# A change to a kernel

A Trainium2 kernel in Tile. Each change is traced through the code before it is run; then its result is given, and at the end why.

## The inputs

From the reference program:

~~~python
D_MODEL = 2048
BATCH = 1
SEQ = 512
DEPTH = 1
DEC_BATCH = 1
DEC_SEQ = 64
PAST_LEN = 128
CHUNK = 64
MIX_W = D_MODEL
ATT_W = MIX_W // 2
SSM_W = MIX_W // 4
POOL_W = MIX_W - ATT_W - SSM_W
N_HEADS = 16
HEAD_DIM = ATT_W // N_HEADS
N_PREV_CHUNKS = 8
PREV_ROWS = N_PREV_CHUNKS * CHUNK
BAND_ROWS = PREV_ROWS + CHUNK
REL_CLIP = 256
SSM_GC = 16
SSM_GROUPS = SSM_W // SSM_GC
SSM_STATE = 64
DT_MIN = 1e-3
DT_MAX = 1e-1
POOL_WINDOWS = (2, 4, 8, 16)
POOL_GROUP_W = POOL_W // len(POOL_WINDOWS)
POOL_HIST = max(POOL_WINDOWS) - 1
IN_COLS = 4 * ATT_W + 2 * SSM_W + 2 * POOL_W
IN_SPLITS = (ATT_W, 2 * ATT_W, 3 * ATT_W, 4 * ATT_W, 4 * ATT_W + SSM_W,
             4 * ATT_W + 2 * SSM_W, 4 * ATT_W + 2 * SSM_W + POOL_W)
EPS = 1e-6
NEG_INF = -1e30
kernel_name = 'hymba_streaming_encoder_step'
~~~

The reference program's inputs, by name, type and shape:

~~~text
x_prompt: float32 [1, 512, 2048]
x_sample: float32 [1, 64, 2048]
c_prompt: float32 [1, 2048]
c_sample: float32 [1, 2048]
cache_k: float32 [1, 1, 128, 16, 64]
cache_v: float32 [1, 1, 128, 16, 64]
state_ssm_re: float32 [1, 1, 32, 64]
state_ssm_im: float32 [1, 1, 32, 64]
state_pool: float32 [1, 1, 15, 512]
norm_g: float32 [1, 2048]
w_ada: float32 [1, 2048, 6144]
b_ada: float32 [1, 6144]
w_in: float32 [1, 2048, 6144]
rel_bias: float32 [1, 16, 513]
ssm_a_re: float32 [1, 32, 64]
ssm_a_im: float32 [1, 32, 64]
ssm_log_dt: float32 [1, 32]
ssm_b_re: float32 [1, 32, 64, 16]
ssm_b_im: float32 [1, 32, 64, 16]
ssm_c_re: float32 [1, 32, 16, 64]
ssm_c_im: float32 [1, 32, 16, 64]
ssm_d: float32 [1, 32, 16]
w_glu: float32 [1, 512, 1024]
b_glu: float32 [1, 1024]
w_pool: float32 [1, 4, 128, 128]
pool_scale: float32 [1, 512]
branch_norm_g: float32 [1, 2048]
w_out: float32 [1, 2048, 2048]
final_norm_g: float32 [2048]
~~~

## The kernel

This version passes the check below. Parts that the changes do not touch are left out, as marked.

~~~python
import math
from contextlib import ExitStack
import concourse.bass as bass
import concourse.tile as tile
from concourse import mybir
from concourse._compat import with_exitstack
from concourse.masks import make_identity
F32 = mybir.dt.float32
F32R = mybir.dt.float32r
I32 = mybir.dt.int32
AF = mybir.ActivationFunctionType
ALU = mybir.AluOpType
PSUM = bass.MemoryType.PSUM
D = 2048
NP = 512
NS = 64
NT = NP + NS
KT = D // 128
HC = NT // 2
NH = 16
EPS = 1e-6
MAGIC = 12582912.0
EXTW = 639
PW = 15 + NP + 15 + NS
WR = 3
WLOAD = 2
WAHEAD = 2
ADA2 = 3
S5_SPREAD = 231
PRE = 2
F1CUT = ((6,), (0,), (1, 2, 3, 4, 5))
MANUAL = 0
GT = (15, 11)
DISCN = 3
HELD = 3
LASTORD = (4, 0, 1, 2, 3)
LASTENG = ("PE", "DVE", "Activation")
WARM = (0, 4, 3, 0, 4)
PSN = 100
W1POS = (2, 2)
SPLIT0 = 1
ORDERED = ("PE", "SP", "DVE", "Activation")
@with_exitstack
def kernel_body(ctx, tc, xp, xs, xT, cT, wada_ss, wada_g, bsh, bsc, bgate, ng, wf1, wrest,
                                   ext, ckT, cv, sprm, sbr, sbi, scr, sci, sh0, sd, wglu, bglu,
                                   spool, wpool, pscale, gbr, wout, gfin,
                                   y_p, y_s, k_o, v_op, v_os, ssm_o, pool_o):
    nc = tc.nc
    V, A, G, PE, SY = nc.vector, nc.scalar, nc.gpsimd, nc.tensor, nc.sync
    const = ctx.enter_context(tc.tile_pool(name="const", bufs=1))
    ckp = ctx.enter_context(tc.tile_pool(name="ckp", bufs=14))
    wp = ctx.enter_context(tc.tile_pool(name="wp", bufs=3))
    def ck(name, dt=F32, shape=(128, 4, NT)):
        return ckp.tile(list(shape), dt, tag="ck", name=name)
    def mul(o, a, b):
        V.tensor_tensor(o, a, b, op=ALU.mult)
    def add(o, a, b):
        V.tensor_tensor(o, a, b, op=ALU.add)
    def sub(o, a, b):
        V.tensor_tensor(o, a, b, op=ALU.subtract)
    def ts(o, a, s1_, s2_, op0, op1):
        V.tensor_scalar(o, a, s1_, s2_, op0=op0, op1=op1)
    def stt(o, a, s, b, op0, op1):
        V.scalar_tensor_tensor(o, in0=a, scalar=s, in1=b, op0=op0, op1=op1)
    ident = const.tile([128, 128], F32, name="ident")
    make_identity(nc, ident)
    onesr = const.tile([128, 128], F32R, name="onesr")
    V.tensor_scalar(onesr, ident, 0.0, 1.0, op0=ALU.mult, op1=ALU.add)
    ones = onesr.bitcast(F32)
    scT = const.tile([128, KT, 2], F32, name="scT")
    cTt = const.tile([128, KT, 2], F32, name="cTt")
    A.dma_start(cTt, cT)
    A.activation(scT, cTt, AF.Silu)
    pre = const.tile([128, 1], F32, name="pre")
    A.activation(pre, scT[:, 0, 0:1], AF.Sqrt, scale=0.0)
    xc = [ck(f"xc{c}") for c in range(4)]
    for n in range(8):
        SY.dma_start(xc[n // 2][:, 2 * (n % 2):2 * (n % 2) + 2], xT[n])
    prm = const.tile([128, 4, KT], F32, name="prm")
    SY.dma_start(prm[:, 0], bsh)
    SY.dma_start(prm[:, 1], bsc)
    SY.dma_start(prm[:, 2], ng)
    SY.dma_start(prm[:, 3], gbr)
    ssqa = const.tile([128, NT], F32, name="ssqa")
    def rms_inv(pool, ssq, n, bias, hbias, shape, tag):
        v = pool.tile(shape, F32, tag=tag + "v", name="v")
        s = pool.tile(shape, F32, tag=tag + "s", name="s")
        ts(v, ssq, -0.5 / n, hbias, ALU.mult, ALU.add)
        if bias is None:
            A.activation(s, v, AF.Sqrt, scale=-2.0)
        else:
            A.activation(s, ssq, AF.Sqrt, scale=1.0 / n, bias=bias)
        r = pool.tile(shape, F32, tag=tag + "r", name="r")
# ... lines 94 to 99 left out
    pp = psctx.enter_context(tc.tile_pool(name="pp", bufs=2, space=PSUM))
    pm = psctx.enter_context(tc.tile_pool(name="pm", bufs=4, space=PSUM))
    def mtile(name, shape=(128, 512)):
        return pm.tile(list(shape), F32, tag="m", name=name)
# ... lines 104 to 109 left out
    def w_load():
        n = wstate[0]
        t = wp.tile([128, 1024], F32, tag="wr", name="w", bufs=WR)
        src = wsrc[n]
        SY.dma_start(t.rearrange("p (a b) -> p a b", a=src.shape[1]), src)
        wraw[n] = t
        wstate[0] += 1
    def w_split():
        n = wstate[1]
        while wstate[0] <= n:
            w_load()
        t = wraw.pop(n)
        wh = wp.tile([128, 1024], F32R, tag="wh", name="wh")
        A.copy(wh, t)
        wl = wp.tile([128, 1024], F32R, tag="wl", name="wl")
        sub(wl, t, wh.bitcast(F32))
        wsplit[n] = (wh, wl)
        wstate[1] += 1
    def w_next(a):
        n = wstate[2]
        wstate[2] += 1
        while wstate[0] < min(n + 1 + WLOAD, len(wsrc)):
            w_load()
        while wstate[1] < min(n + 1 + WAHEAD, len(wsrc)):
            w_split()
        return [t.rearrange("p (a b) -> p a b", a=a) for t in wsplit.pop(n)]
    hh, hl = [], []
    st = ExitStack()
    sp = st.enter_context(tc.tile_pool(name="sp", bufs=4))
    s1 = st.enter_context(tc.tile_pool(name="s1", bufs=2))
    sc = s1.tile([128, KT, 32], F32, name="sc", bufs=1)
    G.memset(sc, 0.0)
    V.tensor_copy(sc[:, :, 0:2], scT)
    adat = {}
    w1t = {}
    w3 = []
    def load_w1(b):
        if b % 3 == 0:
            w3.append(ck("w3", F32, (128, 3, 768)))
        w = w3[-1][:, b % 3]
        SY.dma_start(w, wf1[b])
        w1t[b] = w
    def load_ada(b):
        for half in range(2):
            if b % 3 == 2:
                a = ck("adac", F32, (128, 8, 256))
            else:
                a = sp.tile([128, 8, 256], F32, tag="ada", name="ada")
            if half == W1POS[b > 0]:
                load_w1(b)
            SY.dma_start(a, wada_ss[b, :, 8 * half:8 * half + 8])
            adat[b, half] = a
        if W1POS[b > 0] == 2:
            load_w1(b)
    m4s = {}
    sm = const.tile([128, 3, 16], F32, name="sm")
    h0 = const.tile([128, 2, 16], F32, name="h0")
    d4 = const.tile([128, 4], F32, name="d4")
    eye4 = const.tile([128, 32], F32, name="eye4")
    V.tensor_reduce(out=eye4, in_=ident.rearrange("p (g t) -> p t g", g=4), op=ALU.add, axis=mybir.AxisListType.X)
    bg = const.tile([128, 8], F32, name="bg")
    tmp = const.tile([128, 24, 16], F32, name="tmp")
    ki = const.tile([128, 16], I32, name="ki")
    pwr = const.tile([128, 16, 5], F32, name="pwr")
    pwi = const.tile([128, 16, 5], F32, name="pwi")
    wr_ = const.tile([128, 16, 4], F32, name="wr_")
    wi_ = const.tile([128, 16, 4], F32, name="wi_")
    hfin = const.tile([128, 4, 16], F32, name="hfin")
    T = [tmp[:, i] for i in range(24)]
    def ssm_load():
        SY.dma_start(sm, sprm)
        SY.dma_start(h0, sh0)
        SY.dma_start(d4, sd)
        SY.dma_start(bg, bglu)
    def vexp(o, x, k, r):
        ts(r, x, -87.3, 88.7, ALU.max, ALU.min)
        ts(k, r, 1.4426950408889634, MAGIC, ALU.mult, ALU.add)
        V.tensor_scalar(k, k, -MAGIC, None, op0=ALU.add)
        yield
        stt(r, k, -0.693359375, r, ALU.mult, ALU.add)
        stt(r, k, 2.12194440e-4, r, ALU.mult, ALU.add)
        cf = [1.0 / math.factorial(i) for i in range(7, 0, -1)]
        V.tensor_scalar(o, r, cf[0], None, op0=ALU.mult)
        for i_, cc in enumerate(cf[1:]):
            stt(o, o, cc, r, ALU.add, ALU.mult)
            if i_ % 3 == 1:
                yield
        ts(ki, k, 127.0, 8388608.0, ALU.add, ALU.mult)
        stt(o, o, 1.0, ki.bitcast(F32), ALU.add, ALU.mult)
        yield
    def cmul(o_r, o_i, a_r, a_i, b_r, b_i, t1, t2, neg_im=False):
        mul(t1, a_r, b_r)
        mul(t2, a_i, b_i)
        sub(o_r, t1, t2)
        mul(t1, a_r, b_i)
        mul(t2, a_i, b_r)
        if neg_im:
            stt(o_i, t1, -1.0, t2, ALU.mult, ALU.subtract)
        else:
            add(o_i, t1, t2)
# ... lines 210 to 212 left out
    def disc():
# ... lines 214 to 217 left out
        mul(ang, ai, dt_)
        ts(k0_, ang, 0.15915494309189535, MAGIC, ALU.mult, ALU.add)
        V.tensor_scalar(k0_, k0_, -MAGIC, None, op0=ALU.add)
        yield
        stt(r0, k0_, -6.28125, ang, ALU.mult, ALU.add)
        stt(r0, k0_, -0.0019350051879882812, r0, ALU.mult, ALU.add)
        stt(r0, k0_, -3.0199159819840997e-07, r0, ALU.mult, ALU.add)
        yield
        V.tensor_scalar(r0, r0, 0.5, None, op0=ALU.mult)
        mul(r2, r0, r0)
        cf = [(-1.0) ** i / math.factorial(2 * i + 1) for i in range(7, -1, -1)]
        V.tensor_scalar(sh, r2, cf[0], None, op0=ALU.mult)
        yield
        for i_, cc in enumerate(cf[1:-1]):
# ... lines 232 to 235 left out
        cf = [(-1.0) ** i / math.factorial(2 * i) for i in range(8, -1, -1)]
        V.tensor_scalar(ch_, r2, cf[0], None, op0=ALU.mult)
        for i_, cc in enumerate(cf[1:-1]):
            stt(ch_, ch_, cc, r2, ALU.add, ALU.mult)
            if i_ % 3 == 2:
                yield
        V.tensor_scalar(ch_, ch_, 1.0, None, op0=ALU.add)
        yield
        stt(sn_, sh, 2.0, ch_, ALU.mult, ALU.mult)
        mul(cs_, sh, sh)
        ts(cs_, cs_, -2.0, 1.0, ALU.mult, ALU.add)
        yield
        V.memset(pwr[:, :, 0], 1.0)
        V.memset(pwi[:, :, 0], 0.0)
        mul(pwr[:, :, 1], mag, cs_)
        yield
        mul(pwi[:, :, 1], mag, sn_)
        for i in range(2, 5):
            cmul(pwr[:, :, i], pwi[:, :, i], pwr[:, :, i - 1], pwi[:, :, i - 1], pwr[:, :, 1], pwi[:, :, 1], t1, t2)
            yield
        cmul(e2r, e2i, cs_, sn_, cs_, sn_, t1, t2)
        yield
        cmul(e4r, e4i, e2r, e2i, e2r, e2i, t1, t2)
        yield
        mul(t1, mag, mag)
        mul(rho, t1, t1)
        mul(t1, ar, ar)
        yield
        mul(t2, ai, ai)
        add(den, t1, t2)
        V.reciprocal(den, den)
        yield
        V.tensor_scalar(nr, pwr[:, :, 1], -1.0, None, op0=ALU.add)
        ni = pwi[:, :, 1]
        mul(t1, nr, ar)
        mul(t2, ni, ai)
        yield
        add(t1, t1, t2)
        mul(cor, t1, den)
        mul(t1, ni, ar)
        yield
        mul(t2, nr, ai)
        sub(t1, t1, t2)
        mul(coi, t1, den)
        yield
        for s in range(4):
            cmul(wr_[:, :, s], wi_[:, :, s], pwr[:, :, 3 - s], pwi[:, :, 3 - s], cor, coi, t1, t2)
            yield
    first = ExitStack()
    first.enter_context(tc.manual_schedule(engines={getattr(mybir.EngineType, e) for e in ORDERED}))
    pas = {}
    def ada_mm(b, half):
        if half == 0:
            pas[b] = mtile("pa")
        pa = pas[b]
        for k in range(8 * half, 8 * half + 8):
            g = k % 4
            PE.matmul(pa[32 * g:32 * g + 32, 0:256], sc[:, k], adat[b, k // 8][:, k % 8], start=(k < 4),
                      stop=(k >= KT - 4))
    def ada_sel(b):
        pa = pas.pop(b)
        S = s1.tile([128, 256], F32, tag="S", name="S", bufs=1)
        A.copy(S, pa[:, 0:256])
        for z in range(2):
            PE.transpose(pa[:, 256 + 128 * z:384 + 128 * z], S[:, 128 * z:128 * z + 128], ident)
        m4 = s1.tile([128, 4], F32, tag="m4", name="m4", bufs=4)
        V.tensor_reduce(out=m4.rearrange("p (z t) -> p z t", z=2), op=ALU.add, axis=mybir.AxisListType.X,
                        in_=pa[:, 256:512].rearrange("p (z g t) -> p z t g", z=2, g=4)[:, :, 0:2])
        V.tensor_scalar(m4[:, 0:2], m4[:, 0:2], prm[:, 0, b:b + 1], None, op0=ALU.add)
        ts(m4[:, 2:4], m4[:, 2:4], prm[:, 1, b:b + 1], prm[:, 2, b:b + 1], ALU.add, ALU.mult)
        m4s[b] = m4
    for b in range(PRE):
        load_ada(b)
    warm = pp.tile([128, 2, 512], F32, tag="pj", name="warm")
    def fill(n):
        for _ in range(WARM[n]):
            PE.matmul(warm[:, 0, 0:128], ident, ones, start=True, stop=True)
    pss = mtile("pss", (128, 5, PSN))
    ends = (3, 7, 11, 13, 15)
    for n in range(16):
        xv = xc[n // 4][:, n % 4]
        if n == 0 or n - 1 in ends:
            acc = wp.tile([128, NT], F32, tag="wr" if n >= 12 else "wh", name="acc")
            A.activation(acc, xv, AF.Square)
            continue
        sq = wp.tile([128, NT], F32, tag="wl", name="sq")
        A.activation(sq, xv, AF.Square)
        add(acc, acc, sq)
        if n not in ends:
            continue
        fill(min(n // 4, 3) if n < 15 else 0)
        for t in range(5):
            t0 = 128 * t if t < 4 else NT - 128
            PE.matmul(pss[:, t], acc[:, t0:t0 + 128], ones[:, 0:PSN], start=n == 3 and t == 0, stop=n == 15,
                      skip_group_check=True)
    V.tensor_scalar(prm[:, 1], prm[:, 1], 1.0, None, op0=ALU.add)
    ada_mm(0, 0)
    wsp = {}
    def split_w(b):
        w = w1t.pop(b)
        wh = wp.tile([128, 768], F32R, tag="wh", name="w1h")
        A.copy(wh, w)
        wl = wp.tile([128, 768], F32R, tag="wl", name="w1l")
        sub(wl, w, wh.bitcast(F32))
        wsp[b] = w, wh, wl
    r = rms_inv(s1, pss[:, :, 0], D, None, -0.5 * EPS, [128, 5], "n")
    rb = pp.tile([128, 2, 512], F32, tag="pj", name="rb")
    rstdx = s1.tile([128, NT], F32, tag="rstdx", name="rstdx", bufs=1)
    for t in range(5):
        rt = r[:, t:t + 1].to_broadcast([128, 128])
        if t < 4:
            PE.matmul(rb[:, 0, 128 * t:128 * t + 128], rt, ident, start=True, stop=True)
        else:
            PE.matmul(rb[:, 1, 0:64], rt, ident[:, 64:128], start=True, stop=True)
    ada_mm(0, 1)
    mul(xc[0][:, 0, 0:NP], xc[0][:, 0, 0:NP], rb[:, 0])
    mul(xc[0][:, 0, NP:NT], xc[0][:, 0, NP:NT], rb[:, 1, 0:64])
    ada_sel(0)
    split_w(0)
    fill(4)
    fA = pp.tile([128, 2, 512], F32, tag="pj", name="fA")
    fB = pp.tile([128, 2, 512], F32, tag="pj", name="fB")
# ... lines 358 to 362 left out
    def modulate(b):
        m4 = m4s.pop(b)
        c, i = divmod(b, 4)
        if i == 0:
            hh.append(ck(f"hh{c}", F32R))
            hl.append(ck(f"hl{c}", F32R))
        xv = xc[c][:, i]
        hs = s1.tile([128, 64], F32, tag="hs", name="hs", bufs=3)
        parts = [(0, slice(0, NP)), (1, slice(NP, NT))]
        if b == 0:
            for t, tk in parts:
                A.activation(hh[c][:, i, tk], xv[:, tk], AF.Identity, scale=m4[:, 2 + t:3 + t], bias=m4[:, t:t + 1])
            A.copy(rstdx[:, 0:NP], rb[:, 0])
            A.copy(rstdx[:, NP:NT], rb[:, 1, 0:64])
            ts(hs, xv[:, NP:NT], m4[:, 3:4], m4[:, 1:2], ALU.mult, ALU.add)
            ts(xv[:, 0:NP], xv[:, 0:NP], m4[:, 2:3], m4[:, 0:1], ALU.mult, ALU.add)
            sub(hl[c][:, i, 0:NP], xv[:, 0:NP], hh[c][:, i, 0:NP].bitcast(F32))
            sub(hl[c][:, i, NP:NT], hs, hh[c][:, i, NP:NT].bitcast(F32))
            blk[b] = *wsp.pop(b), hs
            return
        for t, tk in parts[::-1] if b == 1 else parts:
            stt(xv[:, tk], xv[:, tk], m4[:, 2 + t:3 + t], rstdx[:, tk], ALU.mult, ALU.mult)
            if t:
                V.tensor_scalar(hs, xv[:, NP:NT], m4[:, 1:2], None, op0=ALU.add)
        for t, tk in parts:
            A.activation(hh[c][:, i, tk], xv[:, tk], AF.Identity, bias=m4[:, t:t + 1])
        for t, tk in ((0, slice(0, NP)), (1, slice(NP, NT))):
            stt(hl[c][:, i, tk], xv[:, tk], m4[:, t:t + 1], hh[c][:, i, tk].bitcast(F32), ALU.add, ALU.subtract)
        w, wh, wl = wsp.pop(b)
        blk[b] = w, wh, wl, hs
    def first_tiles(b, fs):
        w, wh, wl, hs = blk[b]
        c, i = divmod(b, 4)
        f0, l0 = b == 0, b == KT - 1
        for f in fs:
            if f < 6:
                wsl = slice(128 * f, 128 * f + 128)
                PE.matmul(f1p[f], wh[:, wsl], hh[c][:, i, 0:NP], start=f0, stop=False)
                PE.matmul(f1p[f], wl[:, wsl], hh[c][:, i, 0:NP], start=False, stop=False)
                PE.matmul(f1p[f], wh[:, wsl], hl[c][:, i, 0:NP], start=False, stop=l0)
            else:
                for g in range(4):
                    PE.matmul(fS[32 * g:32 * g + 32], hs[:, 32 * (g // 2):32 * (g // 2) + 32],
                              w[:, 384 * (g % 2):384 * (g % 2) + 384], start=f0, stop=l0, skip_group_check=True)
    def first_block():
        w, wh, wl, hs = blk[0]
        for n, (ws, xs_) in enumerate(((wh, hh), (wl, hh), (wh, hl))):
            for f in range(6):
                PE.matmul(f1p[f], ws[:, 128 * f:128 * f + 128], xs_[0][:, 0, 0:NP], start=n == 0, stop=False)
                if n == 1 and f == 2:
                    ada_sel(1)
                    modulate(1)
            if n == 0:
                first_tiles(0, (6,))
                ada_mm(1, 0)
                ada_mm(1, 1)
    modulate(0)
    dg_ = disc()
    for b in range(KT):
        if b + PRE < KT:
            load_ada(b + PRE)
        if b + 1 < KT:
            split_w(b + 1)
        if b == KT - 2:
            for n in range(3):
                w_load()
        if b == 0:
            first_block()
            ssm_load()
            continue
        first_tiles(b, F1CUT[0])
        if b + 1 < KT:
            ada_mm(b + 1, 0)
            ada_mm(b + 1, 1)
        first_tiles(b, F1CUT[1])
        if b + 1 < KT:
            ada_sel(b + 1)
            modulate(b + 1)
        if b == KT - 2:
            for n in range(1):
                w_split()
        first_tiles(b, F1CUT[2])
        for _ in range(DISCN if b >= 2 else 0):
            next(dg_, None)
    for n in range(0):
        w_load()
    for _ in dg_:
        pass
    SS = ck("SS", F32, (128, 384))
    A.copy(SS[:, 0:192], fS[:, 0:192])
    V.tensor_copy(SS[:, 192:384], fS[:, 192:384])
    fT = mtile("fT")
    i2 = ident.rearrange("p (a f t) -> p f a t", a=2, f=2)
    for f in range(6):
        PE.matmul(fT[:, 64 * f:64 * f + 64], SS[:, 128 * (f % 3):128 * (f % 3) + 128], i2[:, f // 3], start=True,
                  stop=True)
    st.close()
    def f1_pieces(f):
        return [(f1p[f], 0, NP), (fT[:, 64 * f:64 * f + 64], NP, NS)]
    pend = []
    def proj_steps(done):
        ps = pp.tile([128, 2, 512], F32, tag="pj", name="pj")
        for k in range(KT):
            if k % 8 == 0:
                wh, wl = w_next(8)
            c, i = divmod(k, 4)
            for ws, hs, first, last in ((wh, hh, True, False), (wh, hl, False, False), (wl, hh, False, True)):
                for ch in range(2):
                    PE.matmul(ps[:, ch, 0:HC], ws[:, k % 8], hs[c][:, i, HC * ch:HC * ch + HC],
                              start=(k == 0 and first), stop=(k == KT - 1 and last))
            if k == KT - 1:
                nxt = done(ps)
                if callable(nxt):
                    pend.append(nxt)
            yield
            if k in (2, 7, 12) and pend:
                nxt = pend.pop(0)()
                if callable(nxt):
                    pend.append(nxt)
    def pj_pieces(ps):
        return [(ps[:, 0, 0:HC], 0, HC), (ps[:, 1, 0:NP - HC], HC, NP - HC), (ps[:, 1, NP - HC:HC], NP, NS)]
    def interleave(gens, units, total):
        n, done = 0, 0
        for g in gens:
            for _ in g:
                n += 1
                while done < len(units) and done * total < n * len(units):
                    units[done]()
                    done += 1
        while done < len(units):
            units[done]()
            done += 1
    at = ExitStack()
    ap1 = at.enter_context(tc.tile_pool(name="ap1", bufs=1, reuse_waits="tile"))
# ... lines 497 to 499 left out
    def att_load(j):
        Tb = ap1.tile([128, 2, 512], F32, tag="Tb", name="Tb", bufs=2)
        SY.dma_start(Tb, bass.AP(tensor=ext.tensor, offset=ext.offset + 2 * j * EXTW,
                                 ap=[[1, 128], [EXTW, 2], [1, 512]]))
        G.memset(Tb[0:64, :, 0:64], -1e30)
        Tbs[j] = Tb
    def kv_load(j):
        kv = ck("kv", F32, (128, 2304))
        kf, vf = kv[:, 0:704], kv[:, 704:704 + NT]
        vt = kv[:, 1280:2048].rearrange("p (b d) -> p b d", b=6)
        SY.dma_start(kf[:, NP:NP + 128], ckT[j])
        SY.dma_start(vt[:, 4], cv[:, j])
        G.memset(vt[64:128, 5], 0.0)
        kvs[j] = (kf, vf, vt)
    def q_col(h, t0):
        return t0 if h == 0 else t0 + 640 if t0 < NP else t0 + 64
    def evac_q(j, pieces):
        Q1 = ap1.tile([128, 2 * NT], F32R, tag="Q1", name="Q1", bufs=2)
        Q1s[j] = Q1
        for ps, t0, n in pieces:
            for h in range(2):
                a, o = halves[h]
                c0 = q_col(h, t0)
                A.activation(Q1[a, c0:c0 + n], ps[a], AF.Copy, scale=0.125)
                stt(Q1[o, c0:c0 + n], ps[a], 0.125, Q1[a, c0:c0 + n].bitcast(F32), ALU.mult, ALU.subtract)
    def evac_k(j, pieces):
        kf = kvs[j][0]
        for ps, t0, n in pieces:
            o = t0 if t0 < NP else 640
            A.copy(kf[:, o:o + n], ps)
        SY.dma_start(k_o[j, :, 0:NP], kf[:, 0:NP])
        SY.dma_start(k_o[j, :, NP:NT], kf[:, 640:704])
    def evac_v(j, pieces):
        if j not in kvs:
            kv_load(j)
        vf = kvs[j][1]
        for ps, t0, n in pieces:
            V.tensor_copy(vf[:, t0:t0 + n], ps)
    def att_units(j):
        kf, vf, vt = kvs[j]
        Q1, Tb = Q1s[j], Tbs[j]
        K, PT, P = {}, [], {}
        def mid():
            K1 = ap1.tile([128, 2, 704], F32R, tag="K1", name="K1")
            K2 = ap1.tile([128, 2, 704], F32R, tag="K2", name="K2")
            K[0], K[1] = K1, K2
            for h in range(2):
                a, o = halves[h]
                A.copy(K1[a, h], kf[a])
                A.copy(K1[o, h], kf[a])
                sub(K2[a, h], kf[a], K1[a, h].bitcast(F32))
                sub(K2[o, h], kf[a], K1[a, h].bitcast(F32))
        def vtr():
            pv = mtile("pv", (128, 4, 128))
            for i in range(4):
                PE.transpose(pv[:, i], vf[:, 128 * i:128 * i + 128], ident)
            pw = mtile("pw", (128, 128))
            PE.transpose(pw[0:64], vf[:, NP:NT], ident)
            A.copy(vt[:, 0:4], pv)
            A.copy(vt[0:64, 5], pw[0:64])
            SY.dma_start(v_op[:, j].rearrange("(b p) d -> p b d", p=128), vt[:, 0:4])
            SY.dma_start(v_os[:, j], vt[0:64, 5])
        def softmax(h, i):
# ... lines 563 to 567 left out
            p = ap1.tile([128, 512], F32, tag="P", name="P", bufs=4)
            P[h, i] = p
            s4 = ap1.tile([128, 4], F32, tag="s4", name="s4", bufs=4)
# ... lines 571 to 582 left out
            for n, (r, g, b0) in enumerate(parts):
                V.tensor_tensor_reduce(out=p[r, 0:nk], in0=ps[r, n], in1=Tb[r, g, ::-1][:, b0:b0 + nk], scale=1.0,
                                       scalar=-3.0e38, op0=ALU.add, op1=ALU.max, accum_out=s4[r, 0:1])
            V.tensor_scalar(s4[:, 1:2], s4[:, 0:1], -1.0, None, op0=ALU.mult)
            A.activation(p[:, 0:nk], p[:, 0:nk], AF.Exp, bias=s4[:, 1:2], accum_out=s4[:, 2:3])
            V.reciprocal(s4[:, 3:4], s4[:, 2:3])
            V.tensor_scalar(p[:, 0:nk], p[:, 0:nk], s4[:, 3:4], None, op0=ALU.mult)
        def ptrans(h, i):
            ptp, pts = PT[h]
            p = P.pop((h, i))
            q0 = 128 * i
            nb = i + 1 if i < 4 else 2
            tp = mtile("tp", (128, nb, 128))
            for kb in range(nb):
                PE.transpose(tp[:, kb], p[:, 128 * kb:128 * kb + 128], ident)
            dst = ptp[:, 0:nb, q0:q0 + 128] if i < 4 else pts
            if i % 2 == 0 and i < 4:
                V.tensor_copy(dst, tp)
            else:
                A.copy(dst, tp)
        def av():
            av_ = mtile("av")
            for kb in range(4):
                for h in range(2):
                    PE.matmul(av_[64 * h:64 * h + 64, 128 * kb:512], vt[:, kb, 64 * h:64 * h + 64],
                              PT[h][0][:, kb, 128 * kb:512], start=(kb == 0), stop=(kb == 3), skip_group_check=True)
            avs = mtile("avs", (128, 64))
            for b in range(2):
                for h in range(2):
                    PE.matmul(avs[64 * h:64 * h + 64], vt[:, 4 + b, 64 * h:64 * h + 64],
                              PT[0][1][:, b, 64 * h:64 * h + 64], start=(b == 0), stop=(b == 1), skip_group_check=True)
            if j % 4 == 0:
                y_att.append(ck(f"yatt{j // 4}"))
            y = y_att[j // 4][:, j % 4]
            A.copy(y[:, 0:NP], av_)
            A.copy(y[:, NP:NT], avs)
            if j == 0:
                A.activation(ssqa, y, AF.Square)
            else:
                sq = ap1.tile([128, NT], F32, tag="sq", name="sq")
# ... lines 623 to 626 left out
        for n in range(len(hi) + 3):
            def unit(n=n):
                if n < len(hi):
                    softmax(*hi[n])
                if n >= 3:
                    ptrans(*hi[n - 3])
            units.append(unit)
        units.insert(-1, lambda: None)
        units.append(av)
        return units
    order = ExitStack()
    if MANUAL:
        order.enter_context(tc.manual_schedule(engines={mybir.EngineType.PE}))
    for j in range(2):
        att_load(j)
# ... lines 642 to 650 left out
    def proj_v(j):
        yield from proj_steps(lambda ps: evac_v(j, pj_pieces(ps)))
    def proj_kq(j):
        att_load(j)
        for e in (evac_k, evac_q):
            yield from proj_steps(lambda ps, e=e: e(j, pj_pieces(ps)))
    def proj_u(f):
        yield from proj_steps(lambda ps: evac_u(f, ps))
    uTs = []
    def evac_u(f, ps):
        if f == 0:
            uTs.append(ck("uT"))
        A.copy(uTs[0][:, f].rearrange("p (c t) -> p c t", c=2), ps[:, :, 0:HC])
    interleave([proj_v(1), proj_kq(2), proj_v(3)], att_units(0) + att_units(1), 64)
    for j in range(2, 7):
# ... lines 666 to 671 left out
    yp_ = ctx.enter_context(tc.tile_pool(name="ysp", bufs=1))
    ysp0 = yp_.tile([128, 8, 128], F32R, name="ysp0")
    zp = zs.enter_context(tc.tile_pool(name="zp", bufs=1, reuse_waits="tile"))
    ss = ExitStack()
    s5 = ss.enter_context(tc.tile_pool(name="s5", bufs=1, reuse_waits="tile"))
    def branch_rstd(tiles, ssq, width, out):
        v, s = tiles
        for ch in range(2):
            ps = mtile("bps", (128, HC))
            cs = slice(HC * ch, HC * ch + HC)
            PE.matmul(ps, ones, ssq[:, cs], start=True, stop=True)
            ts(v[:, cs], ps, 1.0 / width, EPS, ALU.mult, ALU.add)
        A.activation(s, v, AF.Ln)
        A.activation(out, s, AF.Exp, scale=-0.5)
        mul(s, out, out)
        stt(s, s, -0.5, v, ALU.mult, ALU.mult)
        stt(out, s, 1.5, out, ALU.add, ALU.mult)
    Mo = s5.tile([128, 4, 4, 32], F32, name="Mo")
    G.memset(Mo, 0.0)
    NCH = NT // 4
    U4 = ck("U4", F32, (128, 4, 4, NCH))
    uv = uT.rearrange("p f (j s) -> p f s j", s=4)
    def u4(q):
        for s in range(4):
            (A.copy if s % 2 else V.tensor_copy)(U4[32 * s:32 * s + 32, q], uv[32 * q:32 * q + 32, :, s])
    gT = ck("gT")
    gview = gT.rearrange("p f (j t) -> p f t j", t=4)
    def s5_units(q):
        qs = slice(4 * q, 4 * q + 4)
        t_ = {}
        def op_x():
            ER = ck("ER", F32, (128, 2304))
# ... lines 704 to 706 left out
            tA = s5.tile([128, 4, 160], F32, tag="tA", name="tA")
            tB = s5.tile([128, 4, 160], F32, tag="tB", name="tB")
            t_.update(bc=bc, tA=tA, tB=tB,
                      E=[ER[:, 576 * z:576 * z + 576].rearrange("p (a j) -> p a j", a=4) for z in range(3)])
            X = s5.tile([128, 2, 4, 4, 32], F32, tag="X", name="X")
# ... lines 712 to 716 left out
        def op_xt():
            X = t_["X"]
            XT = s5.tile([128, 2, 4, 128], F32, tag="XT", name="XT")
            for z in range(2):
                tp = mtile("xtp", (128, 4, 128))
                for f in range(4):
                    PE.transpose(tp[:, f], X[:, z, f].rearrange("p s c -> p (s c)"), ident)
                A.copy(XT[:, z], tp)
            t_["XT"] = XT
        def op_c():
            tA, tB, bc = t_["tA"], t_["tB"], t_["bc"]
            Ct = s5.tile([128, 2, 4, 5, 32], F32, tag="Ct", name="Ct")
            pb = [p_[:, qs].unsqueeze(3).to_broadcast([128, 4, 5, 32]) for p_ in (pwr, pwi)]
            cb = [bc[:, 2 + z].unsqueeze(2).to_broadcast([128, 4, 5, 32]) for z in range(2)]
            tx = [a.rearrange("p a (s c) -> p a s c", s=5) for a in (tA, tB)]
            cmul(Ct[:, 0], Ct[:, 1], cb[0], cb[1], pb[0], pb[1], tx[0], tx[1], neg_im=True)
            t_["Ct"] = Ct
        def op_e(part):
# ... lines 735 to 742 left out
            if part == 2:
                for z in range(2):
                    A.copy(E[z][:, :, 128:144], E[z][:, :, 0:16])
                A.copy(E[2], rho[:, qs].unsqueeze(2).to_broadcast([128, 4, NCH]))
                V.memset(E[2][:, :, 0:129:128], 0.0)
        def op_k():
            X, Ct = t_["X"], t_["Ct"]
            km = mtile("km", (128, 4, 32))
            for z in range(2):
                for f in range(4):
                    PE.matmul(km[32 * f:32 * f + 32].rearrange("p t c -> p (t c)"), X[:, z, f, 3],
                              Ct[:, z, f, 0:4].rearrange("p t c -> p (t c)"), start=(z == 0), stop=(z == 1),
                              skip_group_check=True)
            Kc = s5.tile([128, 4, 32], F32, tag="Kc", name="Kc")
            A.copy(Kc[:, 1:4], km[:, 1:4])
            stt(Kc[:, 0], eye4, d4[:, q:q + 1], km[:, 0], ALU.mult, ALU.add)
            for f in range(4):
                for s in range(4):
                    A.copy(Mo[32 * s:32 * s + 32, f, s:4], Kc[32 * f:32 * f + 32, 0:4 - s])
        def op_g(fp):
            E, tA, tB, XT = t_["E"], t_["tA"], t_["tB"], t_["XT"]
            if fp == 0:
                t_["Z"] = s5.tile([128, 2, 4, NCH], F32, tag="X", name="Z")
            Z = t_["Z"]
# ... lines 767 to 778 left out
        def op_s():
            Z, E = t_["Z"], t_["E"]
            for z in range(2):
                mul(t1[:, 0:4], rho[:, qs], h0[:, z, qs])
                add(Z[:, z, :, 128], Z[:, z, :, 128], t1[:, 0:4])
            for z in range(2):
                V.tensor_tensor_scan(Z[:, z].rearrange("p a j -> p (a j)"), E[2].rearrange("p a j -> p (a j)"),
                                     Z[:, z].rearrange("p a j -> p (a j)"), 0.0, op0=ALU.mult, op1=ALU.add)
        def op_h():
            Z, E, tA, tB = t_["Z"], t_["E"], t_["tA"], t_["tB"]
            H = s5.tile([128, 2, 4, NCH + 1], F32, tag="XT", name="H")
            cmul(H[:, 0, :, 1:NCH + 1], H[:, 1, :, 1:NCH + 1], Z[:, 0], Z[:, 1], E[0], E[1],
                 tA[:, :, 0:NCH], tB[:, :, 0:NCH])
            for z in range(2):
                A.copy(hfin[:, z, qs], H[:, z, :, 128])
                A.copy(hfin[:, 2 + z, qs], H[:, z, :, NCH])
                A.copy(H[:, z, :, 128], h0[:, z, qs])
                V.memset(H[:, z, :, 0], 0.0)
            t_["H"] = H
# ... lines 798 to 814 left out
    def gate_z(y, ps):
        z = zp.tile([128, 2, HC], F32, tag="z", name="z")
        with tc.high_priority():
            A.activation(z, ps[:, :, 0:HC], AF.Silu)
        yv = y.rearrange("p (c t) -> p c t", c=2)
        mul(yv, yv, z)
    def ptemp():
        return [zp.tile([128, PW], F32, tag=f"w{z}", name=f"w{z}") for z in range(2)]
    def att_scale():
        branch_rstd([w[:, 0:NT] for w in ptemp()], ssqa, 1024, ssqa)
    def gate_att(f, ps):
        y = y_att[f // 4][:, f % 4]
        stt(y, y, prm[:, 3, f:f + 1], ssqa, ALU.mult, ALU.mult)
        gate_z(y, ps)
    cinv = zp.tile([128, 16], F32, name="cinv")
    for t in range(16):
        G.memset(cinv[:, t:t + 1], 1.0 / (t + 1))
    psc = zp.tile([128, 4], F32, name="psc")
    SY.dma_start(psc, pscale)
    ssqp = zp.tile([128, NT], F32, name="ssqp")
    ypool = []
    def pool_branch(g, ps):
# ... lines 837 to 839 left out
        e = zp.tile([128, PW], F32, tag="e", name="e")
        G.memset(e[:, 0:15], 0.0)
        SY.dma_start(e[:, 527:542], spool[:, g])
        wpl = zp.tile([128, 128], F32, tag="wpl", name="wpl")
        SY.dma_start(wpl, wpool[g])
        for pv_, t0, n in pj_pieces(ps):
            o = 15 + t0 if t0 < NP else 542
            A.copy(e[:, o:o + n], pv_)
        SY.dma_start(pool_o[:, 0, g], e[:, 512:527])
        SY.dma_start(pool_o[:, 1, g], e[:, 591:606])
# ... lines 850 to 859 left out
    def pool_out(g, wn, e, src, df, wpl):
        y_pool = ypool[0]
        stt(df[:, 0:NP], src[:, 15:527], 1.0 / wn, e[:, 15:527], ALU.mult, ALU.subtract)
        stt(df[:, NP:NT], src[:, 542:606], 1.0 / wn, e[:, 542:606], ALU.mult, ALU.subtract)
        tw = zp.tile([128, 16], F32, tag="tw", name="tw")
        mul(tw[:, 0:wn - 1], src[:, 15:15 + wn - 1], cinv[:, 0:wn - 1])
        sub(df[:, 0:wn - 1], tw[:, 0:wn - 1], e[:, 15:15 + wn - 1])
        return lambda: lambda: pool_mm(g, df, wpl)
    def pool_mm(g, df, wpl):
# ... lines 869 to 876 left out
        else:
            sq = zp.tile([128, NT], F32, tag="e", name="sq3")
            A.activation(sq, y_pool[:, g], AF.Square)
            add(ssqp, ssqp, sq)
        return (lambda: pool_scale) if g == 3 else None
    def pool_scale():
        y_pool = ypool[0]
        branch_rstd([w[:, 0:NT] for w in ptemp()], ssqp, 512, ssqp)
        for f in range(4):
            stt(y_pool[:, f], y_pool[:, f], prm[:, 3, 12 + f:13 + f], ssqp, ALU.mult, ALU.mult)
    gens = [proj_steps(lambda ps, f=f: gate_att(f, ps)) for f in range(8)]
    gens += [proj_steps(lambda ps, g=g: pool_branch(g, ps)) for g in range(4)]
# ... lines 889 to 891 left out
    for q in range(4):
        u = s5_units(q)
        units += u[0:2] + late + u[2:-1]
        late = u[-1:]
    units += [lambda: None] * 2 + late
    def split_g():
        a, b = ck("gh", F32R), ck("gl", F32R)
        gg.extend((a, b))
        for f in range(4):
            A.copy(a[:, f], gT[:, f])
            sub(b[:, f], gT[:, f], a[:, f].bitcast(F32))
    gg = []
# ... lines 904 to 908 left out
    ssqs = s5.tile([128, NT], F32, tag="X", name="ssqs")
    for f in range(4):
        wh, wl = w_next(4)
        ps2 = {}
        for part in (1, 0):
            if part == 0:
                pg_ = pp.tile([128, 2, 512], F32, tag="pj", name="pg")
# ... lines 916 to 919 left out
            for k in range(4):
                for ws, gs, first, last in ((wh, gh, True, False), (wh, gl, False, False), (wl, gh, False, True)):
                    for chn in range(2):
                        PE.matmul(ps[chn], ws[:, k, 128 * part:128 * part + 128],
                                  gs[:, k, HC * chn:HC * chn + HC], start=(k == 0 and first), stop=(k == 3 and last))
        sg = s5.tile([128, 2, HC], F32, tag="tA", name="sg")
        for chn in range(2):
# ... lines 927 to 930 left out
        else:
            sq = s5.tile([128, NT], F32, tag="tB", name="sq2")
            A.activation(sq, y_ssm[:, f], AF.Square)
            add(ssqs, ssqs, sq)
    def ssm_scale():
        rstd = s5.tile([128, NT], F32, tag="XT", name="rstd")
        v = s5.tile([128, NT], F32, tag="tA", name="bv")
        s = s5.tile([128, NT], F32, tag="tB", name="bs")
        branch_rstd([v, s], ssqs, 512, rstd)
        for f in range(4):
            stt(y_ssm[:, f], y_ssm[:, f], prm[:, 3, 8 + f:9 + f], rstd, ALU.mult, ALU.mult)
    yh, yl = {}, {}
    def split_y(c, src):
        a, b = ck(f"yh{c}", F32R), ck(f"yl{c}", F32R)
        yh[c], yl[c] = a, b
        for i in range(4):
            A.copy(a[:, i], src[:, i])
            sub(b[:, i], src[:, i], a[:, i].bitcast(F32))
    interleave([proj_steps(lambda ps, f=f: gate_z(y_ssm[:, f], ps)) for f in range(4)], [ssm_scale], 4)
# ... lines 950 to 953 left out
    pf = ctx.enter_context(tc.tile_pool(name="pf", bufs=8, space=PSUM, reuse_waits="tile"))
    fin = ctx.enter_context(tc.tile_pool(name="fin", bufs=2, reuse_waits="tile"))
    ysp1 = fin.tile([128, 8, 128], F32R, name="ysp1", bufs=1)
    ysp = [(ysp0, ysp1)[k // 8][:, k % 8] for k in range(KT)]
    KO = list(range(8)) + list(range(12, 16)) + list(range(8, 12))
    def split_sample(c, src):
        for i in range(4):
            k = 4 * c + i
            A.copy(ysp[k][:, 0:64], src[:, i, NP:NT])
            sub(ysp[k][:, 64:128], src[:, i, NP:NT], ysp[k][:, 0:64].bitcast(F32))
    for c, src in ((0, y_att[0]), (1, y_att[1]), (3, ypool[0]), (2, y_ssm)):
# ... lines 965 to 972 left out
    ssqf = fin.tile([128, 5, 5], F32, name="ssqf", bufs=1)
    gates, accs, gfs, sums, tms = {}, {}, {}, {}, {}
    def gate_units(n):
        def acc_k(kp):
            if kp == 0:
                bgt = fin.tile([128, 512], F32, tag="gf", name="bgt", bufs=1)
                SY.dma_start(bgt, bass.AP(tensor=bgate.tensor, offset=bgate.offset + 512 * n, ap=[[0, 128], [1, 512]]))
                accs[n] = [fin.tile([128, 512], F32, tag=f"acc{t}", name="acc", bufs=1) for t in range(2)] + [bgt]
            a = fin.tile([128, 2, 512], F32, tag="ada2", name="ada2", bufs=ADA2)
            SY.dma_start(a, wada_g[n, :, 2 * kp:2 * kp + 2])
            for i in range(2):
                k = 2 * kp + i
                for t in range(2):
                    if k == 0:
                        V.tensor_scalar(accs[n][t], a[:, i], scT[:, k, t:t + 1], None, op0=ALU.mult)
                    else:
                        stt(accs[n][t], a[:, i], scT[:, k, t:t + 1], accs[n][t], ALU.mult, ALU.add)
        hl_ = {}
        def split_gate(t):
            acc = accs[n][t]
            ah = fin.tile([128, 512], F32R, tag="ah", name="ah", bufs=1)
            A.copy(ah, acc)
            al = fin.tile([128, 512], F32R, tag="al", name="al", bufs=1)
            sub(al, acc, ah.bitcast(F32))
            hl_[t] = ah, al
        def bcast(t):
            if t == 0:
                gates[n] = []
            pg = pf.tile([128, 512], F32, tag="f", name="pg2")
            PE.matmul(pg, onesr, hl_[t][0], start=True, stop=False)
            PE.matmul(pg, onesr, hl_[t][1], start=False, stop=True)
            g_ = fin.tile([128, 512], F32, tag=f"gt{t}", name="gt", bufs=1)
# ... lines 1005 to 1009 left out
            gf = fin.tile([128, 512], F32, tag="gf", name="gf", bufs=1)
# ... lines 1011 to 1014 left out
    def out_steps(tiles, po, f0, l0, wh, wl, k, i):
        c, ci = divmod(k, 4)
        for t in tiles:
            if t < 4:
                s_ = slice(128 * t, 128 * t + 128)
                PE.matmul(po[t], yh[c][:, ci, s_], wh[:, i], start=f0, stop=False)
                PE.matmul(po[t], yh[c][:, ci, s_], wl[:, i], start=False, stop=False)
                PE.matmul(po[t], yl[c][:, ci, s_], wh[:, i], start=False, stop=l0)
            else:
                PE.matmul(po[t], ysp[k], wh[:, i], start=f0, stop=False)
                PE.matmul(po[t], ysp[k], wl[:, i], start=False, stop=l0)
    def out_group(po, held):
        for kk in range(8 - held):
            wh, wl = w_next(2)
            for i in range(2):
                out_steps(range(5), po, kk == 0 and i == 0, kk == 7 and i == 1, wh, wl, KO[2 * kk + i], i)
                yield
    def out_mul(t, po, n, cs=slice(0, 512)):
        m = 128 if t < 4 else 64
        tm = fin.tile([128, 512], F32, tag="tm", name="tm")
        tms[t] = tm
        tm = tm[:, cs]
        if t < 4:
            mul(tm, po, gates[n][0][:, cs])
        else:
            lo = fin.tile([128, 512], F32, tag="ah", name="lo", bufs=1)
            A.copy(lo[0:64, cs], po[64:128])
            add(lo[0:64, cs], po[0:64], lo[0:64, cs])
            mul(tm[0:64], lo[0:64, cs], gates[n][1][0:64, cs])
    def out_add(t, n, cs=slice(0, 512)):
        m = 128 if t < 4 else 64
        xv = xo[t][0:m, 512 * n:512 * n + 512][:, cs]
        add(xv, xv, tms[t][0:m, cs])
    def out_gate(t, po, n, cs=slice(0, 512)):
        out_mul(t, po, n, cs)
        out_add(t, n, cs)
    def out_sq(t, n, q, cs=slice(0, 512)):
        m = 128 if t < 4 else 64
        A.activation(tms[t][0:m, cs], xo[t][0:m, 512 * n:512 * n + 512][:, cs], AF.Square, accum_out=ssqf[0:m, t, q:q + 1])
    def out_sum(t):
        m = 128 if t < 4 else 64
        s_ = fin.tile([128, 2], F32, tag="fs1", name="fs", bufs=5)
        V.tensor_reduce(out=s_[0:m, 0:1], in_=ssqf[0:m, t, 0:3], op=ALU.add, axis=mybir.AxisListType.X)
        ts(s_[0:m, 0:1], s_[0:m, 0:1], 1.0 / D, EPS, ALU.mult, ALU.add)
        V.tensor_scalar(s_[0:m, 1:2], s_[0:m, 0:1], -0.5, None, op0=ALU.mult)
        sums[t] = s_
    def out_r(t, q):
        m = 128 if t < 4 else 64
        return rms_inv(fin, ssqf[0:m, t, q:q + 1], D, sums[t][0:m, 0:1], sums[t][0:m, 1:2], [m, 1], "f")
    def out_scale(t, r, c, act=False):
        xv = xo[t][0:128 if t < 4 else 64, 512 * c:512 * c + 512]
        if c == 3:
            stt(xv, xv, r[:, 0:1], gfs[3][0:128 if t < 4 else 64], ALU.mult, ALU.mult)
        elif act:
            A.activation(xv, xv, AF.Copy, scale=r[:, 0:1])
        else:
            V.tensor_scalar(xv, xv, r[:, 0:1], None, op0=ALU.mult)
    def out_store(t, c0, c1):
        m = 128 if t < 4 else 64
        y = y_p[128 * t:128 * t + 128] if t < 4 else y_s
        SY.dma_start(y[:, 512 * c0:512 * c1], xo[t][0:m, 512 * c0:512 * c1])
    for n in range(3):
        po = {t: pf.tile([128, 512], F32, tag="f", name="po2") for t in range(5)}
# ... lines 1078 to 1085 left out
    po = {t: pf.tile([128, 512], F32, tag="f", name="po2") for t in range(5)}
# ... lines 1087 to 1091 left out
    with tc.manual_schedule(engines={getattr(mybir.EngineType, e) for e in LASTENG}):
        r = {}
        t0 = None
        A.activation(pre, ssqf[:, 0, 0:1], AF.Sqrt)
        for t in LASTORD[:-1]:
# ... lines 1097 to 1099 left out
            out_sq(t, 3, 3)
            if t0 is not None:
                out_scale(t0, r[t0], 3)
                out_store(t0, 2, 4)
# ... lines 1104 to 1110 left out
        poB = pf.tile([128, 512], F32, tag="f", name="poB")
# ... lines 1112 to 1125 left out
        for z, f in ((0, 1.0), (1, -0.5)):
            ts(sums[tl][:, z:z + 1], ssqf[:, tl, 3:4], f / D, sums[tl][:, z:z + 1], ALU.mult, ALU.add)
        out_scale(t, r[t], 2)
        out_store(t, 2, 3)
# ... lines 1130 to 1140 left out
def _layout(i):
    import numpy as np
    def f32(a):
        return np.ascontiguousarray(a)
    o = {}
    o["xp"] = f32(i["x_prompt"][0])
    o["xs"] = f32(i["x_sample"][0])
    o["xT"] = f32(np.concatenate([i["x_prompt"][0], i["x_sample"][0]], axis=0).reshape(576, 8, 2, 128).transpose(1, 3, 2, 0))
    c2 = np.concatenate([i["c_prompt"], i["c_sample"]], axis=0)
    o["cT"] = f32(c2.reshape(2, 16, 128).transpose(2, 1, 0))
    wa = i["w_ada"][0].reshape(16, 128, 3, 16, 128)
# ... lines 1152 to 1166 left out
    rb = i["rel_bias"][0]
    o["ext"] = f32(np.concatenate([rb[:, 129:513], np.repeat(rb[:, 512:513], 255, axis=1)], axis=1))
    o["ckT"] = f32(i["cache_k"][0, 0].reshape(128, 8, 128).transpose(1, 2, 0))
    o["cv"] = f32(i["cache_v"][0, 0].reshape(128, 8, 128))
    def gs(a):
        r = a.reshape((4, 4, 2) + a.shape[1:])
        return np.moveaxis(r, [2, 3, 1, 0], [0, 1, 2, 3])
    o["sprm"] = f32(np.stack([gs(i["ssm_a_re"][0]).reshape(128, 16), gs(i["ssm_a_im"][0]).reshape(128, 16),
                              gs(np.repeat(i["ssm_log_dt"][0][:, None], 64, axis=1)).reshape(128, 16)], axis=1))
    o["sh0"] = f32(np.stack([gs(i["state_ssm_re"][0, 0]).reshape(128, 16),
                             gs(i["state_ssm_im"][0, 0]).reshape(128, 16)], axis=1))
    for n, k in (("sbr", "ssm_b_re"), ("sbi", "ssm_b_im"), ("scr", "ssm_c_re"), ("sci", "ssm_c_im")):
        a = i[k][0]
# ... lines 1180 to 1198 left out
_INS = ["xp", "xs", "xT", "cT", "wada_ss", "wada_g", "bsh", "bsc", "bgate", "ng", "wf1", "wrest", "ext", "ckT", "cv",
        "sprm", "sbr", "sbi", "scr", "sci", "sh0", "sd", "wglu", "bglu", "spool", "wpool", "pscale", "gbr",
        "wout", "gfin"]
_OUTS = [("y_p", (512, 2048)), ("y_s", (64, 2048)), ("k_o", (8, 128, 576)), ("v_op", (512, 8, 128)),
         ("v_os", (64, 8, 128)), ("ssm_o", (128, 4, 16)), ("pool_o", (128, 2, 4, 15))]
def _build(nc, arrays):
    args = []
    for name in _INS:
        a = arrays[f"in_{name}_dram"]
        args.append(nc.dram_tensor(f"in_{name}_dram", a.shape, mybir.dt.from_np(a.dtype), kind="ExternalInput").ap())
    for n, (name, shape) in enumerate(_OUTS):
        args.append(nc.dram_tensor(f"out_{n}_dram", shape, F32, kind="ExternalOutput").ap())
    with tile.TileContext(nc) as tc:
        kernel_body(tc, *args)
def _unlayout(y_p, y_s, k_o, v_op, v_os, ssm_o, pool_o):
    import numpy as np
    k = k_o.reshape(16, 64, 576).transpose(2, 0, 1)
    s = ssm_o.reshape(2, 64, 4, 4, 4).transpose(2, 4, 3, 0, 1).reshape(4, 32, 64)
    p = pool_o.transpose(1, 3, 2, 0).reshape(2, 15, 512)
    c = np.ascontiguousarray
    return (c(y_p[None]), c(y_s[None]),
            c(k[None, None, 0:512]), c(v_op.reshape(1, 1, 512, 16, 64)), c(s[None, None, 0]), c(s[None, None, 1]),
            c(p[None, None, 0]),
            c(k[None, None, 512:576]), c(v_os.reshape(1, 1, 64, 16, 64)), c(s[None, None, 2]), c(s[None, None, 3]),
            c(p[None, None, 1]))
def kernel(**inputs):
    import concourse.bacc as bacc
    from concourse.bass_utils import run_bass_kernel_spmd
    nc = bacc.Bacc("TRN2", target_bir_lowering=False, num_devices=1)
    arrays = {f"in_{n}_dram": a for n, a in _layout(inputs).items()}
    _build(nc, arrays)
    r = run_bass_kernel_spmd(nc, [arrays], core_ids=[0])
    return _unlayout(*[r.results[0][f"out_{n}_dram"] for n in range(len(_OUTS))])
~~~

## The check

Each version is built for the chip and then run in the instruction-level simulator with its race detector on. The run must end, and the outputs must be finite and agree with the reference within bounds. A version can fail by a data race, a semaphore race, a deadlock, NaN or inf, wrong values, a read of memory that it has not written, or a refusal by the build. The simulator fills memory that was never written with NaN and refuses most reads of bytes that still belong to an earlier tile. Tile gives a tile its slot at its first write; tiles of one tag take their slots in the order in which the code first writes them, while other ready work may be reordered; a deadlock over slots is found when the kernel is built. The race detector takes semaphore waits and drains, with what follows from them, as order. Queue order serves between TensorE's matmuls and transposes, except in the row-tile case below; on another engine it does not order a compute instruction's write after an earlier compute instruction's read, whatever the distance. It also counts as data races, when nothing orders them, two engines on one PSUM bank and 32-partition quadrant, reads included; two matmuls from different row tiles of one tiling mode into one bank and quadrant; and two Pool instructions in which different Q7 cores both read or both write the same 16 partitions, the cores being counted from each operand's start partition. A wait on an engine's compute instruction covers its earlier compute instructions. Most reads of SBUF or PSUM bytes last written under another tensor's name are refused, padding included.

## Change 1, to the kernel above

~~~diff
--- before.py
+++ after.py
@@ -32,6 +32,7 @@
 MANUAL = 0
 GT = (15, 11)
 DISCN = 3
+PAIRS = 6
 HELD = 3
 LASTORD = (4, 0, 1, 2, 3)
 LASTENG = ("PE", "DVE", "Activation")
@@ -284,26 +285,32 @@
     first = ExitStack()
     first.enter_context(tc.manual_schedule(engines={getattr(mybir.EngineType, e) for e in ORDERED}))
     pas = {}
-    def ada_mm(b, half):
-        if half == 0:
+    def ada_mm(b, half, z=0):
+        if half == 0 and z == 0:
             pas[b] = mtile("pa")
-        pa = pas[b]
+        pa = pas[b - z]
         for k in range(8 * half, 8 * half + 8):
             g = k % 4
-            PE.matmul(pa[32 * g:32 * g + 32, 0:256], sc[:, k], adat[b, k // 8][:, k % 8], start=(k < 4),
-                      stop=(k >= KT - 4))
-    def ada_sel(b):
+            PE.matmul(pa[32 * g:32 * g + 32, 256 * z:256 * z + 256], sc[:, k], adat[b, k // 8][:, k % 8],
+                      start=(k < 4), stop=(k >= KT - 4), skip_group_check=z > 0)
+    def ada_sel(b, nb=1):
         pa = pas.pop(b)
-        S = s1.tile([128, 256], F32, tag="S", name="S", bufs=1)
-        A.copy(S, pa[:, 0:256])
-        for z in range(2):
-            PE.transpose(pa[:, 256 + 128 * z:384 + 128 * z], S[:, 128 * z:128 * z + 128], ident)
-        m4 = s1.tile([128, 4], F32, tag="m4", name="m4", bufs=4)
-        V.tensor_reduce(out=m4.rearrange("p (z t) -> p z t", z=2), op=ALU.add, axis=mybir.AxisListType.X,
-                        in_=pa[:, 256:512].rearrange("p (z g t) -> p z t g", z=2, g=4)[:, :, 0:2])
-        V.tensor_scalar(m4[:, 0:2], m4[:, 0:2], prm[:, 0, b:b + 1], None, op0=ALU.add)
-        ts(m4[:, 2:4], m4[:, 2:4], prm[:, 1, b:b + 1], prm[:, 2, b:b + 1], ALU.add, ALU.mult)
-        m4s[b] = m4
+        S = s1.tile([128, 512], F32, tag="S", name="S", bufs=1)
+        A.copy(S[:, 0:256 * nb], pa[:, 0:256 * nb])
+        for y in range(nb):
+            o = 256 * (y if nb == 2 else 1)
+            for z in range(2):
+                PE.transpose(pa[:, o + 128 * z:o + 128 * z + 128], S[:, 256 * y + 128 * z:256 * y + 128 * z + 128],
+                             ident)
+        for y in range(nb):
+            o = 256 * (y if nb == 2 else 1)
+            c = b + y
+            m4 = s1.tile([128, 4], F32, tag="m4", name="m4", bufs=4)
+            V.tensor_reduce(out=m4.rearrange("p (z t) -> p z t", z=2), op=ALU.add, axis=mybir.AxisListType.X,
+                            in_=pa[:, o:o + 256].rearrange("p (z g t) -> p z t g", z=2, g=4)[:, :, 0:2])
+            V.tensor_scalar(m4[:, 0:2], m4[:, 0:2], prm[:, 0, c:c + 1], None, op0=ALU.add)
+            ts(m4[:, 2:4], m4[:, 2:4], prm[:, 1, c:c + 1], prm[:, 2, c:c + 1], ALU.add, ALU.mult)
+            m4s[c] = m4
     for b in range(PRE):
         load_ada(b)
     warm = pp.tile([128, 2, 512], F32, tag="pj", name="warm")
@@ -418,32 +425,58 @@
                 ada_mm(1, 1)
     modulate(0)
     dg_ = disc()
-    for b in range(KT):
-        if b + PRE < KT:
-            load_ada(b + PRE)
+    def weights_ahead(b):
         if b + 1 < KT:
             split_w(b + 1)
         if b == KT - 2:
             for n in range(3):
                 w_load()
+    def disc_steps():
+        for _ in range(DISCN):
+            next(dg_, None)
+    for b in range(PAIRS):
+        if b + PRE < KT:
+            load_ada(b + PRE)
+        weights_ahead(b)
         if b == 0:
             first_block()
             ssm_load()
             continue
+        two = b == PAIRS - 1
         first_tiles(b, F1CUT[0])
-        if b + 1 < KT:
-            ada_mm(b + 1, 0)
-            ada_mm(b + 1, 1)
+        for z in range(1 + two):
+            ada_mm(b + 1 + z, 0, z)
+            ada_mm(b + 1 + z, 1, z)
         first_tiles(b, F1CUT[1])
-        if b + 1 < KT:
-            ada_sel(b + 1)
-            modulate(b + 1)
+        ada_sel(b + 1, 1 + two)
+        modulate(b + 1)
+        first_tiles(b, F1CUT[2])
+        if b >= 2:
+            disc_steps()
+    for b in range(PAIRS, KT, 2):
+        for n in range(b + 2, min(b + 4, KT)):
+            load_ada(n)
+        weights_ahead(b)
+        first_tiles(b, F1CUT[1])
+        modulate(b + 1)
+        first_tiles(b, F1CUT[2])
         if b == KT - 2:
             for n in range(1):
                 w_split()
-        first_tiles(b, F1CUT[2])
-        for _ in range(DISCN if b >= 2 else 0):
-            next(dg_, None)
+        disc_steps()
+        weights_ahead(b + 1)
+        first_tiles(b, F1CUT[0])
+        first_tiles(b + 1, F1CUT[0])
+        if b + 2 < KT:
+            for z in range(2):
+                ada_mm(b + 2 + z, 0, z)
+                ada_mm(b + 2 + z, 1, z)
+        first_tiles(b + 1, F1CUT[1])
+        if b + 2 < KT:
+            ada_sel(b + 2, 2)
+            modulate(b + 2)
+        first_tiles(b + 1, F1CUT[2])
+        disc_steps()
     for n in range(0):
         w_load()
     for _ in dg_:
~~~

### Trace

1. The diff, hunk by hunk.
   - A constant `PAIRS = 6` is added.
   - `ada_mm` gains `z`. It writes columns `256*z` to `256*z+256` of `pas[b - z]`, which is one PSUM bank of tag "m".
   - `ada_sel` gains `nb`. `S` (pool `s1`, tag "S", bufs 1) grows from [128, 256] to [128, 512]. There are up to four transposes and two `m4` tiles.
   - The block loop becomes single blocks 0 to 5, then pairs (6,7) to (14,15). This moves `load_ada`, `split_w`, `first_tiles` and `modulate`, and so the slots of "ada", "ck", "wh", "wl", "hs" and "m4".

2. `ada_mm` indices. At b = 5, `two` is true, so `ada_mm(6, 0, 0)` creates `pas[6]` and `ada_mm(7, half, 1)` uses `pas[7 - 1]`. `adat[7, *]` was filled by `load_ada(b + PRE)` in the same trip. At b = 6, blocks 8 and 9 are loaded at the top and consumed near the bottom. At b = 14, `range(16, 16)` is empty and `b + 2 < KT` is false. No key is missing.

3. PSUM bits. Does the z = 1 `start` damage the z = 0 sums? `start=(k < 4)` clears the bank's bits in quadrant g, including columns 0 to 255. The Trainium skill's PSUM page says that only bits are cleared, not data, and every z = 0 matmul has already been issued, since both halves of z = 0 precede z = 1. Nothing accumulates into columns 0 to 255 afterwards. Within z = 1, quadrant g is started once, at k = g, and accumulated by k = g+4, g+8 and g+12. The sums are right.

4. Transposes. With nb = 2, `A.copy(S[:, 0:512], pa[:, 0:512])` reads the bank first. The four transposes then overwrite columns 0 to 511, and Tile orders write after read on that bank. The reduces take `o = 0` and `o = 256`, matching blocks b and b+1. With nb = 1, `o` is 256 as before. `prm[:, :, c]` uses c = b + y. fp32 operands and partition ranges are unchanged, so this closes.

5. Pair order. In trip b = 6, `weights_ahead(6)` splits weight 7, then `modulate(7)` pops `m4s[7]` (from `ada_sel(6, 2)`) and `wsp[7]`. `weights_ahead(7)` splits weight 8, present from `load_ada(8)`. `first_tiles(7, (6,))` finds `blk[7]`. `modulate(8)` follows `ada_sel(8, 2)`. In the last trip, `weights_ahead(14)` splits 15 and does the three `w_load`s, and `weights_ahead(15)` does nothing. Each block still runs f = 0, 1 to 5 and 6 exactly once. `disc_steps` runs 4 + 10 = 14 times, as before.

6. Could a slot deadlock arise? For "ada" (4 slots), 6 and 7 take the slots of 3 and 4. Block 9 takes 6's after `ada_mm(6)` in trip 5, 10 takes 7's, 12 takes 9's, 13 takes 10's (consumed in trip 8), and 15 takes 12's. Every release lies earlier in program order.

7. "ck" (14 slots), live after the loads:
   - Trip 6: `xc1..3`, four hh/hl, w3(6), two adac(8), w3(9) = 11.
   - Trip 8: two xc, six hh/hl, w3(6), w3(9), two adac(11) = 12.
   - Trip 12: `xc3`, eight hh/hl, w3(12), two adac(14), w3(15) = 13.
   It stays within 14.

8. Small tags. "wh"/"wl": weight 8 is split after the last read of weight 6's halves in `first_tiles(6, F1CUT[2])`, so two are live. At trip 14, `w_split` adds one, within 3. "hs": 6 and 7 are consumed by the two `F1CUT[0]` calls before `modulate(8)` writes the next, within 3. "m4": at most two pending, within 4. "m": one `pa` at a time, still one bank of 512 fp32.

9. Space. `S` grows by 1024 bytes per partition while `sp` and `s1` are open, so the total is worth adding, with 32-byte padding.
   - const: ident 512, onesr 512, scT 128, cTt 128, pre 32, prm 256, ssqa 2304, sm 192, h0 128, d4 32, eye4 128, bg 32, tmp 1536, ki 64, pwr and pwi 640, wr_ and wi_ 512, hfin 256. Sum 7392.
   - ckp: 14 × 9216 = 129024.
   - wp: three tags × 3 × 4096 = 36864.
   These give 173280.
   - sp: 4 × 8192 = 32768.
   - s1 after the change: sc 2048, S 2048, m4 128, hs 768, rstdx 2304, and the three visible `rms_inv` tags at bufs 2, 192. Sum 7488.
   The total is 173280 + 32768 + 7488 = 213536.

10. Against the limit. The Trainium skill's SBUF page gives 224 KiB active less 16 KiB of descriptor scratch, about 208 KiB, which is 212992 bytes. The new total is 544 bytes over. The old total was 212512, which fits with 480 bytes to spare. Lines 94 to 99 and part of `rms_inv` are left out. They could only add bytes, and the three counted tags come to only 192, so removing them would still leave 213344, over the limit.

11. Does the figure of 208 KiB fit the other phases? The last phase holds const, ckp and wp, plus ysp0 4096, ysp1 4096, ada2 12288, gf 2048, acc0/acc1 4096, ah/al 4096, gt0/gt1 4096, tm 4096 and about 480 of small tiles. That is 39392, for a total of 212672, also just under 212992. Both printed phases of the passing version fit under that ceiling by a few hundred bytes. Nothing in the code lets `S` share room: it has its own tag, and `rstdx`, `hs`, `sc` and all four "ada" slots belong to pools that stay open until `st.close()`.

12. Weighing. Order, PSUM bits, slot counts and indices in the paired loop all hold. The riskiest access among them, the second start in the shared bank, is closed by the finished z = 0 group. What remains is met before any instruction runs: the first stage's pools need 213536 bytes per partition where about 212992 are usable. The page's "about" leaves some doubt on the exact ceiling. The forecast is that the build refuses the kernel for lack of SBUF space.

Verdict before the run: the build refuses it (chance of passing: 23 in 100).

### Result

The version was refused by the build.

~~~text
ValueError: Not enough space for pool "s1" with 7.3125 kb per partition, max_allocated=0 in MemoryType.SB. There was 6.625 kb per partition left
  Pool allocated at kernel.py:140
  line 1262, in kernel: _build(nc, arrays)
  line 1245, in _build: kernel_body(tc, *args)
~~~

## Trying a fix

Steps 9 and 10 already found this fault. The message gives `s1` 7.3125 kb, exactly step 9's 7488 bytes, against 6.625 kb, or 6784, left. At least 704 bytes must go; returning `S` to 256 columns saves 1024 and keeps the paired matmuls.

~~~diff
--- before.py
+++ after.py
@@ -296,11 +296,10 @@
     def ada_sel(b, nb=1):
         pa = pas.pop(b)
-        S = s1.tile([128, 512], F32, tag="S", name="S", bufs=1)
-        A.copy(S[:, 0:256 * nb], pa[:, 0:256 * nb])
         for y in range(nb):
             o = 256 * (y if nb == 2 else 1)
+            S = s1.tile([128, 256], F32, tag="S", name="S", bufs=1)
+            A.copy(S, pa[:, 256 * y:256 * y + 256])
             for z in range(2):
-                PE.transpose(pa[:, o + 128 * z:o + 128 * z + 128], S[:, 256 * y + 128 * z:256 * y + 128 * z + 128],
-                             ident)
+                PE.transpose(pa[:, o + 128 * z:o + 128 * z + 128], S[:, 128 * z:128 * z + 128], ident)
         for y in range(nb):
             o = 256 * (y if nb == 2 else 1)
~~~

`s1` returns to 6464 bytes, 320 below the 6784 left. The second `S` waits for the first pair of transposes, which stand earlier in every fixed engine order, so no cycle arises. Those transposes write columns 0 to 255 only; the block in 256 to 511 keeps its data until its own copy. The new risk is that bank order between copy and transposes, which Tile tracks. A second fault in the paired loop could have been hidden, but the recounted slots all close. Chance of passing: 88 in 100.

The patched version passed the check.

The run confirms that the narrower `S` fits and that the paired loop, which the refusal had hidden, passes the check; the patched version was not run on a chip. The patch cures the fault for the check. It gives up the single wide copy: the second `A.copy` now waits for the first two transposes, because `S` has one slot. The paired matmuls and the new block order stay.

## Why change 1 failed

A pool must fit, with all its tags and slots, in what the pools already open leave in each partition. That rule comes from the message. Before the change `s1` took 6464 bytes and fitted with 320 to spare; that small margin protected the passing kernel, and widening `S` spent more than it held.

On a chip. The build refuses this version, so no program exists and nothing reaches a chip.

The trace in hindsight. The forecast was right, and steps 9 and 10 decided it. Two margins in step 10 are false. "544 bytes over" should be 704, and "480 bytes to spare" should be 320: 173280 + 32768 leaves 6944 under 212992, but the pool was left 160 bytes less. Those bytes lie in something not printed or in the exact ceiling, and step 10 did allow that left-out lines could add. The result settles step 12's doubt on whether the pools fit, but not the exact ceiling. Steps 2 to 8 found no second fault, and the patched version, which keeps that paired loop, passed.

To carry over. When a change widens the largest tile of a tag, or adds a tag or a slot, add up all pools open at the same time per partition in bytes, slots and padding included; here 1024 more bytes met a margin of 320.
